# A change to a kernel

A Trainium2 kernel in raw Bass. Each change is traced through the code before it is run; then its result is given, and at the end why.

## The inputs

From the reference program:

~~~python
D_MODEL = 1024
BATCH = 1
SEQ = 4096
DEPTH = 1
DEC_BATCH = 8
DEC_SEQ = 16
PAST_LEN = 1024
CHUNK = 64
SSD_WIDTH = D_MODEL // 2
SSD_HEAD_DIM = 64
SSD_HEADS = SSD_WIDTH // SSD_HEAD_DIM
SSD_GROUPS = 2
SSD_HEADS_PER_GROUP = SSD_HEADS // SSD_GROUPS
SSD_STATE = 128
CONV_WIDTH = 4
CONV_DIM = SSD_WIDTH + 2 * SSD_GROUPS * SSD_STATE
GMLP_WIDTH = D_MODEL - SSD_WIDTH
GMLP_GROUPS = 8
GMLP_GROUP_DIM = GMLP_WIDTH // GMLP_GROUPS
GMLP_CHUNK = 128
IN_PROJ = SSD_WIDTH + CONV_DIM + SSD_HEADS + 2 * GMLP_WIDTH
N_EXPERT_GROUPS = 4
EXPERTS_PER_GROUP = 8
N_EXPERTS = N_EXPERT_GROUPS * EXPERTS_PER_GROUP
TOP_K_IN_GROUP = 2
D_EXPERT = 256
MOE_BLOCK = 128
EPS = 1e-6
kernel_name = "hybrid_ssd_gmlp_hmoe_stream_step"
~~~

The reference program's inputs, by name, type and shape:

~~~text
x_prompt: float32 [1, 4096, 1024]
x_sample: float32 [8, 16, 1024]
cache_conv: float32 [1, 8, 3, 1024]
state_ssm: float32 [1, 8, 8, 64, 128]
norm1_g: float32 [1, 1024]
w_in: float32 [1, 1024, 2568]
conv_w: float32 [1, 4, 1024]
conv_b: float32 [1, 1024]
dt_bias: float32 [1, 8]
a_log: float32 [1, 8]
d_skip: float32 [1, 8]
ssm_norm_g: float32 [1, 512]
ln_v_g: float32 [1, 512]
ln_v_b: float32 [1, 512]
w_spatial: float32 [1, 8, 128, 128]
b_spatial: float32 [1, 8, 128]
w_out: float32 [1, 1024, 1024]
norm2_g: float32 [1, 1024]
w_router_group: float32 [1, 1024, 4]
b_router_group: float32 [1, 4]
w_router_expert: float32 [1, 1024, 32]
b_router_expert: float32 [1, 32]
w_gate: float32 [1, 32, 1024, 256]
w_up: float32 [1, 32, 1024, 256]
w_down: float32 [1, 32, 256, 1024]
final_norm_g: float32 [1024]
~~~

## The kernel

This version passes the check below. Parts that the changes do not touch are left out, as marked.

~~~python
from contextlib import ExitStack
import concourse.bass as bass
from concourse import mybir
F32 = mybir.dt.float32
I32 = mybir.dt.int32
U32 = mybir.dt.uint32
ALU = mybir.AluOpType
ACT = mybir.ActivationFunctionType
AX = mybir.AxisListType
P = 128
D = 1024
KD = D // P
SEQ = 4096
NP = SEQ // P
NT = NP + 1
T = NT * P
SB, SL = 8, 16
H, HD = 8, 64
G, N = 2, 128
W = H * HD
CD = W + 2 * G * N
CB = CD // P
CW = 4
INP = W + CD + H + 2 * W
COL_Z, COL_X, COL_DT, COL_GU, COL_GV = 0, W, W + CD, W + CD + H, W + CD + H + W
NG, EG = 4, 8
NE = NG * EG
DE = 256
NR = NG + NE
R_G1, R_CBIAS, R_CW = 0, KD, KD + CB
R_BSP = R_CW + CW * CB
R_SG = R_BSP + H
R_BSS = R_SG + W // P
NROW = R_BSS + H
N_CONST = 5 + SB + 3 + 2 + 3 + 2
NBLK = 2 * T // P + NE
EPS = 1e-6
ARTANH = (2.000000007681758, 0.6666632164140268, 0.40024595229739224, 0.27965157758356346, 0.28157778304302755)
BIG = 1e30
class Steps:
    def __init__(self, eng, sem, fence=lambda n, k: None):
        self.eng, self.sem, self.base, self.n, self.fence = eng, sem, 0, 0, fence
    def inc(self, ins):
        self.n += 1
        ins.then_inc(self.sem, 1)
    def wait(self):
        self.eng.wait_ge(self.sem, self.base + self.n)
        self.fence(self.base, 0)
    def link(self, ins):
        self.inc(ins)
        self.wait()
    def loop_begin(self, per_turn):
        self.before, self.per_turn = self.base + self.n, per_turn
    def loop_at(self, turn):
        self.base, self.n = turn * self.per_turn + self.before, 0
    def loop_end(self, turns):
        assert self.n == self.per_turn, (self.n, self.per_turn)
        self.base, self.n = self.before + turns * self.per_turn, 0
def after(eng, sem, n):
    if isinstance(n, int) and n <= 0:
        return
    eng.wait_ge(sem, n)
DVE_TURN, POOL_TURN = 102, 32
def build(nc, x_prompt, x_sample, cache_conv, state_ssm, norm1_g, w_in, conv_w, conv_b, dt_bias, a_log,
# ... lines 65 to 68 left out
    with ctx:
        def sb(name, shape, dt=F32):
            return ctx.enter_context(nc.sbuf_tensor(name, shape, dt))
        def ps(name, shape):
            return ctx.enter_context(nc.psum_tensor(name, shape, F32))
        def sem(name):
            return ctx.enter_context(nc.semaphore(name))
        x2_d = nc.dram_tensor("x2_rows", [T, D], F32).ap()
        h2_d = nc.dram_tensor("h2_rows", [T, D], F32).ap()
        ys_d = nc.dram_tensor("expert_rows", [NBLK * P, D], F32).ap()
        slot_d = nc.dram_tensor("slot_tokens", [NE * T, 1], I32).ap()
        ARENA = KD * INP
        arena = sb("arena", [P, ARENA])
# ... lines 82 to 115 left out
        zz = [sb("zz", [P, W])] * 2
# ... lines 117 to 131 left out
        dtw = sb("dtw", [P, 8, H])
# ... lines 133 to 157 left out
        PB = [ps(f"PB{u}", [P, 512]) for u in range(2)]
        TB = [ps(f"TB{u}", [P, 4, P]) for u in range(2)]
        SS = ps("SS", [P, 2, 512])
        YB = ps("YB", [P, 512])
        MB = ps("MB", [P, 512])
        dt_p, acs_p, tot_p = MB[:, 0:H], MB[:, H:2 * H], MB[:, 2 * H:3 * H]
# ... lines 164 to 188 left out
        smp_cache_loaded, smp_st_loaded, smp_ws_loaded = sem("smp_cache_loaded"), sem("smp_st_loaded"), sem("smp_ws_loaded")
# ... lines 190 to 203 left out
        def at_tile(tiles, t):
            if isinstance(t, int):
                return tiles[t, :, :]
            return tiles[bass.ds(t, 1), :, :].rearrange("a p d -> (a p) d")
        def input_tile(t):
            if isinstance(t, int) and t == NP:
                return x_sample.rearrange("b l d -> (b l) d")
            return at_tile(x_tiles, t)
        used = [0]
        def take(n):
            used[0] += n
            assert used[0] <= ARENA, used[0]
            return arena[:, used[0] - n:used[0]]
        CMW = SB * (P + SL)
# ... lines 218 to 228 left out
        WSLOT = KD * 2 * DE + 2 * D
        SLOT = [take(WSLOT) for _ in range(2)]
# ... lines 231 to 241 left out
        def half(b):
            return slice(4 * b, 4 * b + 4)
        def flat(ap):
            return ap.rearrange("p a b -> p (a b)")
        class Turn:
            def __init__(self, j, u):
                self.j, self.u = j, u
                self.i = 2 * j + u
                n = self.i if isinstance(self.i, int) else None
                self.first, self.sample, self.end = n == 0, n == NP, n == NT
                self.prev = not self.first
                self.next, self.next2, self.next3 = (n is None or n + k <= NP for k in (1, 2, 3))
# ... lines 254 to 268 left out
        def transpose8(pe, src, waits, done):
            for b in range(2):
                for sm, n in waits(b):
                    after(pe, s[sm], n)
                for k in range(4):
                    mm = nc.tensor.transpose(TB[b][:, k, :], src(4 * b + k), ident[:])
                mm.then_inc(s[done], 1)
        def block_of(t):
            return lambda c: t[:, c * P:(c + 1) * P]
        def project(pe, u, out, col, n, done, waits):
            for sm, v in waits:
                pe.wait_ge(s[sm], v)
            for k in range(KD):
                mm = nc.tensor.matmul(out, hT[u][:, k, :], w_in_sb[:, k, col:col + n], start=k == 0, stop=k == KD - 1)
            mm.then_inc(s[done], 1)
        def pe_turn(pe, tn):
# ... lines 285 to 303 left out
            for b in range(2):
                mm = nc.tensor.matmul(SS[:, b, :], tot[:], flat(dec[:, half(b), :]), start=True, stop=True)
            mm.then_inc(s["bcast_done"], 1)
            if tn.next:
                project(pe, v, PB[0][:, :], COL_X, 512, "proj0",
                        [("xT_out", 2 * (i + 2)), ("gu_out", 1) if tn.first else ("x2_half", 2 * i - 1)])
            if tn.prev:
                pe.wait_ge(s["h2_ready"], i)
                transpose8(pe, block_of(h2), lambda b: [("xbcT_out", 2 * i + 1 + b)], "h2T_full")
            pe.wait_ge(s["xc_ready"], i + 1)
            after(pe, s["dec_ready"], i)
            pe.wait_ge(s["ein_ready"], i + 1)
            for g in range(G):
                mm = nc.tensor.matmul(cb_p[:, g * P:(g + 1) * P], xc[:, 4 + g, :], xc[:, 6 + g, :], start=True, stop=True)
            mm.then_inc(s["cb_done"], 1)
            for b in range(2):
                pe.wait_ge(*((s["xbcT_out"], 1 + b) if tn.first else (s["h2T_out"], 2 * i - 1 + b)))
                for k in range(4 - 2 * b):
                    mm = nc.tensor.transpose(TB[b][:, k, :], xc[:, 4 * b + k, :], ident[:])
                mm.then_inc(s["xb_full"], 1)
            if tn.next:
                project(pe, v, PB[1][:, :], COL_X + 512, 512, "proj1",
                        [("z_out", 1) if tn.first else ("x2_half", 2 * i)])
            if tn.prev:
                pe_router(pe, i)
            pe.wait_ge(s["v_ready"], i + 1)
            pe.wait_ge(*((s["xbc0_out"], i + 2) if tn.next else (s["x2_half"], 2 * i - 1)))
            if tn.first:
                pe.wait_ge(s["ws_out"], 2)
            ws = wsT_s if tn.sample else wsT
            for h in range(H):
                c = slice(h * HD, (h + 1) * HD)
# ... lines 336 to 352 left out
                    c = slice(g * 256, (g + 1) * 256)
                    mm = nc.tensor.matmul(SS[:, 1, c], btok[:, g * N:(g + 1) * N], xw[:, c], start=True, stop=True)
                mm.then_inc(s["states_done"], 1)
            if tn.next:
                project(pe, v, PB[1][:, :], COL_GV, 512, "proj_gv", [("xbc1_out", i + 2)])
            if tn.prev:
                pe_rank(pe, i, tn.sample)
            if tn.next:
                project(pe, v, PB[0][:, :], COL_GU, 512, "proj_gu", [("ycat_hi", i + 1)])
                project(pe, v, dt_p, COL_DT, H, "dt_done", [("cb_read", 1) if tn.first else ("rank_read", i)])
            if tn.next2:
                pe.wait_ge(s["x_scaled"], i + 3)
                transpose8(pe, block_of(x_in[u]), lambda b: [("xb_out", 2 * i + 1 + b)], "xT_full")
            pe.wait_ge(s["ycat_ready"], i + 1)
            transpose8(pe, block_of(ycat),
                       lambda b: [("xT_out", 2 * i + 5 + b) if tn.next2 else ("xb_out", 2 * i + 1 + b)], "ycT_full")
            if tn.next:
                project(pe, v, PB[1][:, :], COL_Z, 512, "proj_z", [("gv_out", i + 2)])
            pe.wait_ge(s["ycT_out"], 2 * (i + 1))
            if tn.first:
                pe.wait_ge(s["w_scaled"], 2)
            for b in range(2):
                if tn.next:
                    pe.wait_ge(s[("gu_out", "z_out")[b]], i + 2)
                else:
                    pe.wait_ge(*((s["ycat_hi"], i + 1) if b == 0 else (s["x2_half"], 2 * i)))
                for k in range(KD):
                    mm = nc.tensor.matmul(PB[b][:, :], tT[:, k, :], w_out_sb[:, k, b * 512:(b + 1) * 512],
                                          start=k == 0, stop=k == KD - 1)
                mm.then_inc(s[f"out{b}"], 1)
        def pe_router(pe, i):
            pe.wait_ge(s["h2T_out"], 2 * i)
            pe.wait_ge(*((s["rank_read"], NP) if isinstance(i, int) and i == NT else (s["cb_read"], i + 1)))
            for k in range(KD):
                mm = nc.tensor.matmul(lg_p, tT[:, k, :], wr_sb[:, k, :], start=k == 0, stop=k == KD - 1)
            mm.then_inc(s["logits_done"], 1)
        def pe_rank(pe, i, after_decay=False):
            pe.wait_ge(s["pick_ready"], i)
            if after_decay:
                pe.wait_ge(s["smp_dec_out"], 1)
            nc.tensor.matmul(rk_p, stri[:], oh[:, 2, :], start=True, stop=True)
            nc.tensor.matmul(cnt_p, ones[:], oh[:, 2, :], start=True, stop=True).then_inc(s["rank_done"], 1)
        def pe_sample_setup(pe):
            pe.wait_ge(smp_cache_loaded, 16)
            pe.wait_ge(s["state_ready"], NP + 1)
            R = SB * (CW - 1)
            for c in range(CB):
# ... lines 400 to 405 left out
            for q in range(SB):
                pe.wait_ge(*((s["smp_ws_out"], q + 1) if q < 2 else (s["smp_st_out"], q - 1)))
                for k in range(4):
                    mm = nc.tensor.transpose(TB[q % 2][:, k, :], st_old[:, q, k, :], ident[:])
                mm.then_inc(s["smp_st_T"], 1)
        def pe_sample_states(pe):
            pe.wait_ge(s["smp_masks"], 3)
            pe.wait_ge(s["smp_st_out"], SB)
            pe.wait_ge(s["seg_done"], NP + 1)
            for g in range(G):
                for q in range(SB):
                    mm = nc.tensor.matmul(SS[:, 0, g * 256:(g + 1) * 256], cmask[:, g, q * P:(q + 1) * P],
                                          st_T[:, q, g * 256:(g + 1) * 256], start=q == 0, stop=q == SB - 1)
            mm.then_inc(s["yoff_done"], 1)
            pe.wait_ge(s["lg_read"], NP)
            for b in range(4):
                mm = nc.tensor.matmul(sd_p[:, b * SB:(b + 1) * SB], adt_e[:, b * P:(b + 1) * P], row_s[:], start=True, stop=True)
# ... lines 423 to 427 left out
        def pe_end(pe, tn):
            pe.wait_ge(s["h2_ready"], NT)
            transpose8(pe, block_of(h2), lambda b: [("ycT_out", 2 * NT - 1 + b)], "h2T_full")
            pe_router(pe, NT)
            pe_rank(pe, NT)
            for k in range(4):
                mm = nc.tensor.transpose(YB[:, k * P:(k + 1) * P], state[:, k * P:(k + 1) * P], ident[:])
                if k == 0:
                    mm.then_inc(s["dn_full"], 1)
            mm.then_inc(s["stateT_full"], 1)
# ... lines 438 to 459 left out
        def act_turn(act, tn):
# ... lines 461 to 468 left out
                act.wait_ge(s["xbcT_full"], 2 * i + 1 + b)
                if tn.sample:
                    for k in range(4):
                        ins = nc.scalar.activation(xT_s[:, 4 * b + k, :, CW - 1:],
                                                   TB[b][:, k, :].rearrange("p (q l) -> p q l", q=SB), ACT.Copy)
                else:
                    act.wait_ge(s["halo_saved"], i + 1)
                    ins = nc.scalar.activation(xT[:, half(b), CW - 1:], TB[b][:, :, :], ACT.Copy)
                ins.then_inc(s["xbcT_out"], 1)
            act.wait_ge(s["z_out"], i + 1)
            nc.scalar.activation(zz[u][:, :], zz[u][:, :], ACT.Silu).then_inc(s["zs_ready"], 1)
            if tn.next:
                act.wait_ge(s["proj0"], i + 2)
                if isinstance(i, int) and i == NP - 1:
                    act.wait_ge(convp_stored, 16)
                nc.scalar.activation(xbc[:, 0:512], PB[0][:, :], ACT.Copy).then_inc(s["xbc0_out"], 1)
            act.wait_ge(s["conv_done"], i + 1)
            nc.scalar.activation(xc[:, :, :], xc[:, :, :], ACT.Silu).then_inc(s["xc_ready"], 1)
            act.wait_ge(s["ein_ready"], i + 1)
            act.wait_ge(s["state_ready"], i + 1)
            nc.scalar.activation(e_out[:, :], e_in[:, :], ACT.Exp).then_inc(s["eout_ready"], 1)
            act.wait_ge(s["seg_done"], i + 1)
            nc.scalar.activation(dec[:, :, :], dec[:, :, :], ACT.Exp).then_inc(s["decay_ready"], 1)
            if tn.prev:
                act_h2T(act, i)
            act.wait_ge(s["xb_full"], 2 * i + 1)
            after(act, s["gated_ready"], i)
            nc.scalar.activation(xtok[:, :], flat(TB[0][:, :, :]), ACT.Copy).then_inc(s["xb_out"], 1)
            act.wait_ge(s["xb_full"], 2 * i + 2)
            after(act, s["states_done"], i)
            nc.scalar.activation(btok[:, :], flat(TB[1][:, 0:2, :]), ACT.Copy).then_inc(s["xb_out"], 1)
            if tn.next:
                act.wait_ge(s["proj1"], i + 2)
                nc.scalar.activation(xbc[:, 512:], PB[1][:, :], ACT.Copy).then_inc(s["xbc1_out"], 1)
            if tn.prev:
                act.wait_ge(s["gexin_ready"], i)
                nc.scalar.activation(gexo[:, :], gex[:, :], ACT.Exp).then_inc(s["gexout_ready"], 1)
            if tn.next2:
                act_xsq(act, j + 1, u)
            if tn.sample:
                act.wait_ge(s["smp_dec_full"], 1)
                nc.scalar.activation(st_dec, sd_p, ACT.Exp).then_inc(s["smp_dec_out"], 1)
            act.wait_ge(s["gated_ready"], i + 1)
            for g in range(G):
# ... lines 513 to 515 left out
            if tn.next:
                act.wait_ge(s["proj_gv"], i + 2)
                act.wait_ge(s["mixed_done"], i + 1)
                nc.scalar.activation(gv[:, :], PB[1][:, :], ACT.Gelu_apprx_tanh).then_inc(s["gv_out"], 1)
                act.wait_ge(s["proj_gu"], i + 2)
                nc.scalar.activation(gu[v][:, :], PB[0][:, :], ACT.Gelu_apprx_tanh).then_inc(s["gu_out"], 1)
            if tn.next2:
                act_xT(act, i + 2, u)
            if tn.next:
                act.wait_ge(s["dtneg_ready"], i + 2)
                nc.scalar.activation(dtw[:, 2, :], dtw[:, 1, :], ACT.Exp).then_inc(s["dtexp_ready"], 1)
            for b in range(2):
                act.wait_ge(s["ycT_full"], 2 * i + 1 + b)
                after(act, s["logits_done"], i)
                nc.scalar.activation(tT[:, half(b), :], TB[b][:, :, :], ACT.Copy).then_inc(s["ycT_out"], 1)
            if tn.next:
                act.wait_ge(s["proj_z"], i + 2)
                nc.scalar.activation(zz[v][:, :], PB[1][:, :], ACT.Copy).then_inc(s["z_out"], 1)
            act.wait_ge(s["x2_half"], 2 * (i + 1))
            after(act, h2_stored, 16 * i)
            after(act, s["h2T_full"], 2 * i)
            nc.scalar.activation(h2[:, :], x_res[u][:, :], ACT.Square, accum_out=sq[:, 1:2]).then_inc(s["x2sq_ready"], 1)
        def act_xsq(act, j, u):
            act.wait_ge(x_loaded[u], 16 * (j + 1))
            nc.scalar.activation(flat(hT[u][:, :, :]), x_in[u][:, :], ACT.Square, accum_out=sq[:, 0:1]).then_inc(s["xsq_ready"], 1)
        def act_xT(act, t, u):
            for b in range(2):
                act.wait_ge(s["xT_full"], 2 * t + 1 + b)
                nc.scalar.activation(hT[u][:, half(b), :], TB[b][:, :, :], ACT.Copy).then_inc(s["xT_out"], 1)
        def act_h2T(act, i):
            for b in range(2):
                act.wait_ge(s["h2T_full"], 2 * i - 1 + b)
                nc.scalar.activation(tT[:, half(b), :], TB[b][:, :, :], ACT.Copy).then_inc(s["h2T_out"], 1)
        def act_sample_setup(act):
            R = SB * (CW - 1)
            act.wait_ge(s["smp_cache_T"], 1)
            for b in range(2):
                for k in range(4):
                    ins = nc.scalar.activation(xT_s[:, 4 * b + k, :, 0:CW - 1],
                                               SS[:, b, k * R:(k + 1) * R].rearrange("p (q l) -> p q l", q=SB), ACT.Copy)
                ins.then_inc(s["smp_cache_out"], 1)
            for q in range(SB):
                act.wait_ge(s["smp_st_T"], q + 1)
                nc.scalar.activation(st_T[:, q, :], flat(TB[q % 2][:, :, :]), ACT.Copy).then_inc(s["smp_st_out"], 1)
        def act_end(act):
            act_h2T(act, NT)
            act.wait_ge(s["gexin_ready"], NT)
            nc.scalar.activation(gexo[:, :], gex[:, :], ACT.Exp).then_inc(s["gexout_ready"], 1)
            act.wait_ge(s["stateT_full"], 1)
            nc.scalar.activation(tmp[:, :], YB[:, :], ACT.Copy).then_inc(s["stateT_out"], 1)
        def act_phase1(act):
            act.wait_ge(const_loaded, 16 * N_CONST)
            nc.scalar.activation(aneg_b[:, :], alog_b, ACT.Exp).then_inc(s["eout_a"], 1)
            for u in range(2):
                if u == 1:
# ... lines 571 to 573 left out
            act.wait_ge(s["proj0"], 1)
            nc.scalar.activation(xbc[:, 0:512], PB[0][:, :], ACT.Copy).then_inc(s["xbc0_out"], 1)
            act.wait_ge(s["proj1"], 1)
            nc.scalar.activation(xbc[:, 512:], PB[1][:, :], ACT.Copy).then_inc(s["xbc1_out"], 1)
            act.wait_ge(s["proj_gu"], 1)
            nc.scalar.activation(gu[0][:, :], PB[0][:, :], ACT.Gelu_apprx_tanh).then_inc(s["gu_out"], 1)
            act.wait_ge(s["proj_gv"], 1)
            nc.scalar.activation(gv[:, :], PB[1][:, :], ACT.Gelu_apprx_tanh).then_inc(s["gv_out"], 1)
            act.wait_ge(s["dtneg_ready"], 1)
            nc.scalar.activation(dtw[:, 2, :], dtw[:, 1, :], ACT.Exp).then_inc(s["dtexp_ready"], 1)
            act.wait_ge(s["proj_z"], 1)
            nc.scalar.activation(zz[0][:, :], PB[1][:, :], ACT.Copy).then_inc(s["z_out"], 1)
            over_tiles(act, lambda tn: act_turn(act, tn))
        V = nc.vector
        def per_head(ap):
            return ap.rearrange("p (h a) -> p h a", a=1).broadcast_to([P, H, HD])
        def heads(ap):
            return ap.rearrange("p (h d) -> p h d", h=H)
        def dve_turn(dve, st, tn):
            i, j, u = tn.i, tn.j, tn.u
            v = 1 - u
            if tn.end:
                dve_route(dve, st, NT)
                dve_slots(dve, st, NT)
                return
            if tn.sample:
                for b in range(2):
                    dve.wait_ge(s["smp_ws_T"], b + 1)
                    V.tensor_tensor(wsT_s[:, half(b), :], TB[b][:, :, :], over(tri_s, 4), ALU.mult).then_inc(s["smp_ws_out"], 1)
            dve.wait_ge(s["xbcT_out"], 2 * (i + 1))
            tap = cols[:, R_CW:R_CW + CW * CB].rearrange("p (w b) -> p w b", w=CW)
            for w in range(CW - 1, -1, -1):
                for c in range(CB):
                    if tn.sample:
                        src, dst = xT_s[:, c, :, w:w + SL], xc[:, c, :].rearrange("p (q l) -> p q l", q=SB)
                    else:
                        src, dst = xT[:, c, w:w + P], xc[:, c, :]
                    if w == CW - 1:
                        ins = V.tensor_scalar(dst, src, tap[:, w, c:c + 1], cols[:, R_CBIAS + c:R_CBIAS + c + 1], ALU.mult, ALU.add)
                    else:
                        ins = V.scalar_tensor_tensor(out=dst, in0=src, scalar=tap[:, w, c:c + 1], in1=dst, op0=ALU.mult, op1=ALU.add)
                if w > 0:
                    st.link(ins)
            ins.then_inc(s["conv_done"], 1)
            dve.wait_ge(s["conv_done"], i + 1)
            V.tensor_copy(xT[:, :, 0:CW - 1], xT[:, :, P:]).then_inc(s["halo_saved"], 1)
            dve.wait_ge(s["acs_done"], i + 1)
            st.link(V.tensor_copy(e_in[:, 0:2 * H], MB[:, H:3 * H]))
            V.tensor_tensor(e_in[:, 2 * H:], e_in[:, H:2 * H], e_in[:, 0:H], ALU.subtract).then_inc(s["ein_ready"], 1)
            dve.wait_ge(s["bcast_done"], i + 1)
            for h in range(H):
                a = e_in[:, h:h + 1]
                ins = V.tensor_scalar(dec[:, h, :], SS[:, h // 4, (h % 4) * P:(h % 4 + 1) * P], a, a, ALU.min, ALU.subtract)
            ins.then_inc(s["seg_done"], 1)
            dve.wait_ge(s["cb_done"], i + 1)
            V.tensor_tensor(cbm[:, :, :], cb_p.rearrange("p (g t) -> p g t", g=G),
                            over(tri_s if tn.sample else tri, G), ALU.mult).then_inc(s["cb_read"], 1)
            dve.wait_ge(s["cb_read"], i + 1)
            dve.wait_ge(s["decay_ready"], i + 1)
            for g in range(G):
# ... lines 634 to 657 left out
            dve.wait_ge(s["zs_ready"], i + 1)
            V.tensor_tensor(yb[:, :], yb[:, :], zz[u][:, :], ALU.mult).then_inc(s["gated_ready"], 1)
            if tn.sample:
                dve_sample_states(dve, st)
# ... lines 662 to 664 left out
                V.tensor_tensor(state[:, :], state[:, :], SS[:, 1, :], ALU.add).then_inc(s["state_ready"], 1)
            if tn.prev:
                dve_slots(dve, st, i)
            dve.wait_ge(s["yr_ready"], i + 1)
            for g in range(G):
                c = slice(g * 256, (g + 1) * 256)
                ins = V.tensor_scalar(ycat[:, c], yb[:, c], rs[:, 2 + g:3 + g], None, ALU.mult)
            ins.then_inc(s["ycat_ready"], 1)
            if tn.next:
                dve_dt(dve, st, i + 1)
                dve_v(dve, st, i + 1)
            dve.wait_ge(res_loaded[u], 16 * (j + 1))
            for b in range(2):
                c = slice(b * 512, (b + 1) * 512)
                dve.wait_ge(s[f"out{b}"], i + 1)
                V.tensor_tensor(x_res[u][:, c], x_res[u][:, c], PB[b][:, :], ALU.add).then_inc(s["x2_half"], 1)
            dve.wait_ge(s["x2_half"], 2 * (i + 1))
            dve.wait_ge(s["x2r_ready"], i + 1)
            V.scalar_tensor_tensor(out=h2[:, :], in0=x_res[u][:, :], scalar=rs[:, 1:2], in1=g2_b[:, :],
                                   op0=ALU.mult, op1=ALU.mult).then_inc(s["h2_ready"], 1)
        def over(mask, n):
            return mask[:, :].rearrange("p (a t) -> p a t", a=1).broadcast_to([P, n, P])
        def dve_scale_x(dve, t, u):
            dve.wait_ge(s["xr_ready"], t + 1)
            V.tensor_scalar(x_in[u][:, :], x_in[u][:, :], rs[:, 0:1], None, ALU.mult).then_inc(s["x_scaled"], 1)
        def dve_v(dve, st, t):
            dve.wait_ge(s["gv_out"], t + 1)
            st.inc(V.bn_stats(bn6[:, :], gv[:, :]))
            st.wait()
            if not isinstance(t, int):
                V.memset(spare[:, 3:4], 0.0)
            V.bn_aggr(mv[:, :], bn6[:, :]).then_inc(s["bn_ready"], 1)
            dve.wait_ge(s["vr_ready"], t + 1)
            st.link(V.tensor_scalar(gv[:, :], gv[:, :], mv[:, 0:1], rs[:, 4:5], ALU.subtract, ALU.mult))
            st.link(V.tensor_tensor(gv[:, :], gv[:, :], lng_b[:, :], ALU.mult))
            V.tensor_tensor(gv[:, :], gv[:, :], lnb_b[:, :], ALU.add).then_inc(s["v_ready"], 1)
        def dve_dt(dve, st, t):
            dve.wait_ge(s["dt_done"], t + 1)
            V.tensor_tensor(dtw[:, 0, :], dt_p, dtb_b, ALU.add).then_inc(s["dt_read"], 1)
            dve.wait_ge(s["dt_read"], t + 1)
            V.scalar_tensor_tensor(out=dtw[:, 1, :], in0=dtw[:, 0, :], scalar=-1.0, in1=dtw[:, 0, :],
                                   op0=ALU.mult, op1=ALU.min).then_inc(s["dtneg_ready"], 1)
            dve.wait_ge(s["dtexp_ready"], t + 1)
            st.link(V.tensor_scalar(dtw[:, 3, :], dtw[:, 2, :], 2.0, None, ALU.add))
            V.reciprocal(dtw[:, 4, :], dtw[:, 3, :]).then_inc(s["dtrec_ready"], 1)
        def first_max(st, src, n, iota, best, key, work, onehot):
            st.link(V.tensor_reduce(best, src, AX.X, ALU.max))
            st.link(V.tensor_scalar(work, src, best, None, ALU.is_equal))
            st.link(V.tensor_tensor(work, work, iota, ALU.mult))
            st.link(V.tensor_reduce(key, work, AX.X, ALU.min))
            st.link(V.tensor_scalar(onehot, iota, key, None, ALU.is_equal))
        def dve_route(dve, st, i):
            dve.wait_ge(s["logits_done"], i)
            V.tensor_tensor(lgs[:, :], lg_p, rb_b[:, :], ALU.add).then_inc(s["lg_read"], 1)
            dve.wait_ge(s["lg_read"], i)
            gbest, gkey, b1, k1, b2, k2 = (rt[:, c:c + 1] for c in range(6))
            gone = rt[:, 12:16]
            first_max(st, lgs[:, 0:NG], NG, iota_g[:, :], gbest, gkey, eqt[:, 0:NG], gone)
            st.inc(V.tensor_scalar(gex[:, 0:NG], lgs[:, 0:NG], gbest, None, ALU.subtract))
            st.link(V.tensor_scalar(gone, gone, -1.0, BIG, ALU.add, ALU.mult))
            st.link(V.tensor_tensor(em[:, :].rearrange("p (g e) -> p g e", g=NG), lgs[:, NG:].rearrange("p (g e) -> p g e", g=NG),
                                    gone.rearrange("p (g a) -> p g a", a=1).broadcast_to([P, NG, EG]), ALU.add))
            first_max(st, em[:, :], NE, iota_e[:, :], b1, k1, eqt[:, :], oh[:, 0, :])
            st.link(V.scalar_tensor_tensor(out=em[:, :], in0=oh[:, 0, :], scalar=-4.0 * BIG, in1=em[:, :], op0=ALU.mult, op1=ALU.add))
            first_max(st, em[:, :], NE, iota_e[:, :], b2, k2, eqt[:, :], oh[:, 1, :])
            V.tensor_tensor(gex[:, NG:], b2, b1, ALU.subtract).then_inc(s["gexin_ready"], 1)
            V.tensor_tensor(oh[:, 2, :], oh[:, 0, :], oh[:, 1, :], ALU.add).then_inc(s["pick_ready"], 1)
        def dve_slots(dve, st, i):
            k1, k2 = rt[:, 3:4], rt[:, 5:6]
            ssum, den, w1, w2, p1, p2 = (rt[:, c:c + 1] for c in range(6, 12))
            dve.wait_ge(s["gexout_ready"], i)
            st.link(V.tensor_reduce(ssum, gexo[:, 0:NG], AX.X, ALU.add))
            st.link(V.tensor_scalar(den, gexo[:, NG:], 1.0, ssum, ALU.add, ALU.mult))
            st.link(V.reciprocal(w1, den))
            st.inc(V.tensor_tensor(w2, w1, gexo[:, NG:], ALU.mult))
            dve.wait_ge(s["rank_done"], i)
            st.link(V.tensor_tensor(rk[:, :], rk_p, carry[:, :], ALU.add))
            V.tensor_tensor(carry[:, :], carry[:, :], cnt_p, ALU.add).then_inc(s["rank_read"], 1)
            for k, p in ((0, p1), (1, p2)):
                st.link(V.tensor_tensor(eqt[:, :], oh[:, k, :], rk[:, :], ALU.mult))
                st.link(V.tensor_reduce(p, eqt[:, :], AX.X, ALU.add))
            sl = rt[:, 0:3]
            st.inc(V.scalar_tensor_tensor(out=rt[:, 0:1], in0=k1, scalar=float(T), in1=p1, op0=ALU.mult, op1=ALU.add))
            st.link(V.scalar_tensor_tensor(out=rt[:, 1:2], in0=k2, scalar=float(T), in1=p2, op0=ALU.mult, op1=ALU.add))
            after(dve, scattered, 32 * (i - 1))
            st.inc(V.tensor_scalar(slots[:, 0:2], rt[:, 0:2], float(NE * T), None, ALU.add))
            st.inc(V.tensor_copy(slots[:, 2:3], tok_id[:, :]))
            pk = picks[:, bass.ds(i - 1, 1), :].rearrange("p a c -> p (a c)") if not isinstance(i, int) else picks[:, i - 1, :]
            st.inc(V.tensor_copy(pk[:, 0:1], k1))
            st.inc(V.tensor_copy(pk[:, 1:2], k2))
            st.inc(V.tensor_copy(pk[:, 2:4], rt[:, 10:12]))
            st.inc(V.tensor_copy(pk[:, 4:6], rt[:, 8:10]))
            st.wait()
            V.tensor_scalar(tok_id[:, :], tok_id[:, :], float(P), None, ALU.add).then_inc(s["slots_ready"], 1)
            dve.wait_ge(s["slots_ready"], i)
# ... lines 760 to 772 left out
        def dve_sample_states(dve, st):
            dve.wait_ge(s["smp_dec_out"], 1)
            for n in range(8):
                b, w = n // 2, n % 2
                o = st_old[:, half(w), b, :]
                d = st_dec[:, b * SB + 4 * w:b * SB + 4 * w + 4].rearrange("p (q a) -> p q a", a=1).broadcast_to([P, 4, N])
                dve.wait_ge(s["states_done"], NP + 1 + n)
                st.link(V.tensor_tensor(o, o, d, ALU.mult))
                V.tensor_tensor(o, o, SS[:, 1, :].rearrange("p (q n) -> p q n", q=4), ALU.add).then_inc(s["smp_new"], 1)
        def dve_phase1(dve):
            st = Steps(dve, dve_step)
            V.memset(xT[:, :, 0:CW - 1], 0.0).then_inc(s["halo_saved"], 1)
            st.inc(V.memset(carry[:, :], 0.0))
            V.memset(state[:, :], 0.0).then_inc(s["state_ready"], 1)
# ... lines 787 to 810 left out
        def fence(n, k):
            if not isinstance(n, int):
                nc.gpsimd.tensor_tensor(spare[:, k:k + 1], neg_half[:, 0:1], neg_half[:, 0:1], ALU.mult)
        def root(pool, st, out, in_, scale, n):
            st.link(nc.gpsimd.tensor_scalar(out, in_, scale, EPS, ALU.mult, ALU.add))
            return nc.gpsimd.tensor_tensor(out, out, neg_half[:, 0:n], ALU.pow)
        def pool_turn(pool, st, tn):
            i, j, u = tn.i, tn.j, tn.u
            if tn.end:
                pool_scatter(pool, NT)
                return
            if tn.sample:
                pool.wait_ge(s["proj_z"], NT)
                nc.gpsimd.memset(cmask[:, :, :], 0.0).then_inc(s["smp_zero"], 1)
            if tn.next2:
                pool.wait_ge(s["xsq_ready"], i + 3)
                fence(i, 1)
                root(pool, st, rs[:, 0:1], sq[:, 0:1], 1.0 / D, 1).then_inc(s["xr_ready"], 1)
            pool.wait_ge(s["ysq_ready"], i + 1)
            fence(i, 1)
            root(pool, st, rs[:, 2:4], sq[:, 2:4], 1.0 / 256, 2).then_inc(s["yr_ready"], 1)
            if tn.prev:
                pool_scatter(pool, i)
            if tn.next:
                pool_dt(pool, st, i + 1)
                pool_v(pool, st, i + 1)
            if isinstance(i, int) and i == NP - 1:
                pool.wait_ge(s["proj_z"], NT)
                nc.gpsimd.memset(ws_nat[:, :, :], 0.0).then_inc(s["smp_zero"], 1)
            pool.wait_ge(s["x2sq_ready"], i + 1)
            fence(i, 1)
            root(pool, st, rs[:, 1:2], sq[:, 1:2], 1.0 / D, 1).then_inc(s["x2r_ready"], 1)
        def pool_v(pool, st, t):
            pool.wait_ge(s["bn_ready"], t + 1)
            fence(t, 1)
            root(pool, st, rs[:, 4:5], mv[:, 1:2], 1.0, 1).then_inc(s["vr_ready"], 1)
        def pool_dt(pool, st, t):
            g = nc.gpsimd
            pool.wait_ge(s["dtrec_ready"], t + 1)
            after(pool, s["xw_ready"], t)
            r, r2, a = dtw[:, 5, :], dtw[:, 6, :], dtw[:, 7, :]
            st.link(g.tensor_tensor(r, dtw[:, 2, :], dtw[:, 4, :], ALU.mult))
            st.link(g.tensor_tensor(r2, r, r, ALU.mult))
            st.link(g.tensor_scalar(a, r2, ARTANH[4], ARTANH[3], ALU.mult, ALU.add))
            for k in (2, 1, 0):
                st.link(g.tensor_tensor(a, a, r2, ALU.mult))
                st.link(g.tensor_scalar(a, a, ARTANH[k], None, ALU.add))
            st.inc(g.tensor_scalar(dtw[:, 3, :], dtw[:, 0, :], 0.0, None, ALU.max))
            st.link(g.tensor_tensor(a, a, r, ALU.mult))
            st.link(g.tensor_tensor(dt_t[:, :], a, dtw[:, 3, :], ALU.add))
            g.tensor_tensor(adt[:, :], dt_t[:, :], aneg_b[:, :], ALU.mult).then_inc(s["dt_ready"], 1)
            pool.wait_ge(s["dt_ready"], t + 1)
            after(pool, s["ydiag_done"], t)
            mask = tri_s if isinstance(t, int) and t == NP else tri
            g.tensor_tensor(dec[:, :, :], over(mask, H), adt[:, :].rearrange("p (h a) -> p h a", a=1).broadcast_to([P, H, P]),
                            ALU.mult).then_inc(s["trid_ready"], 1)
        def pool_scatter(pool, i):
            pool.wait_ge(s["slots_ready"], i)
            fence(i, 2)
            if isinstance(i, int) and i == 1:
                pool.wait_ge(slots_zeroed, 16 * 8)
            for k in range(2):
                nc.gpsimd.indirect_dma_start(out=slot_d[:, :], out_offset=bass.IndirectOffsetOnAxis(ap=slots[:, k:k + 1], axis=0),
                                             in_=slots[:, 2:3], in_offset=None).then_inc(scattered, 16)
# ... lines 875 to 877 left out
            def select(out, in_, op, fill, base, pattern, mult):
                st.link(g.affine_select(out=out, in_=in_, compare_op=op, fill=fill, base=base, pattern=pattern,
                                        channel_multiplier=mult))
# ... lines 881 to 911 left out
        def sp_turn(sp, tn):
# ... lines 913 to 918 left out
                sp.wait_ge(s["h2_ready"], i)
                sp.dma_start(at_tile(x2_tiles, i - 1), x_res[v][:, :]).then_inc(x2_stored, 16)
                sp.dma_start(at_tile(h2_tiles, i - 1), h2[:, :]).then_inc(h2_stored, 16)
            if tn.next:
                after(sp, x2_stored, 16 * i)
                sp.dma_start(x_res[v][:, :], input_tile(i + 1)).then_inc(res_loaded[v], 16)
            if isinstance(i, int) and i == NP - 1:
                sp.wait_ge(s["xbc1_out"], NP)
                sp.dma_start(conv_prompt[0, 0, :, :], xbc[P - CW + 1:, :]).then_inc(convp_stored, 16)
                sp.wait_ge(s["proj_z"], NT)
                sp.dma_start(cache_sb[0:SB * (CW - 1), :], cache_conv.rearrange("a q l c -> (a q l) c")).then_inc(smp_cache_loaded, 16)
                sp.dma_start(st_old, state_ssm.rearrange("a q (b h) d n -> (h d) (a q) b n", b=4)).then_inc(smp_st_loaded, 16)
                sp.wait_ge(s["smp_zero"], 1)
                for q in range(SB):
                    c = slice(q * SL, (q + 1) * SL)
                    sp.dma_start(ws_nat[c, :, c], w_spatial[0, :, 0:SL, 0:SL].rearrange("h t s -> t h s")).then_inc(smp_ws_loaded, 16)
            if tn.sample:
                sp.wait_ge(s["xbc1_out"], NT)
                for k in range(CW - 1):
                    sp.dma_start(conv_sample[0, :, k, :], xbc[SL - CW + 1 + k::SL, :]).then_inc(convs_stored, 16)
                sp.wait_ge(s["v_ready"], NT)
                sp.dma_start(gmlp_v_sample.rearrange("a q l c -> (a q l) c"), gv[:, :]).then_inc(vs_stored, 16)
# ... lines 941 to 949 left out
            def row(dst, src):
                sp.dma_start(dst, src).then_inc(const_loaded, 16)
                count[0] += 1
# ... lines 953 to 982 left out
        TAB_OFF, TAB_SLOT, TAB_WAIT = 0, 1, 2
# ... lines 984 to 986 left out
        def over_blocks(eng, turn):
            turn(0, 0, False)
            turn(0, 1, False)
            last = NBLK // 2 - 1
            with eng.Fori(1, last) as j:
                turn(j, 0, False)
                turn(j, 1, False)
            turn(last, 0, False)
            turn(last, 1, True)
# ... lines 996 to 1004 left out
            def over_b(x):
                return x.rearrange("p (a e) -> p a e", a=1).broadcast_to(shape)
            def over_e(x):
                return x.rearrange("p (b a) -> p b a", a=1).broadcast_to(shape)
# ... lines 1009 to 1024 left out
            def over_t(x):
                return x.rearrange("p (a e) -> p a e", a=1).broadcast_to(shape2)
# ... lines 1027 to 1034 left out
            def load(e, slot):
                w = SLOT[slot]
                gup = w[:, 0:KD * 2 * DE].rearrange("p (k n) -> p k n", k=KD)
                dn = w[:, KD * 2 * DE:].rearrange("p (k n) -> p k n", k=2)
                def of(x):
                    return x[0, e, :, :] if isinstance(e, int) else x[0, bass.ds(e, 1), :, :].rearrange("a k n -> (a k) n")
                sp.dma_start(gup[:, :, 0:DE], of(w_gate).rearrange("(k p) n -> p k n", p=P)).then_inc(w_loaded, 16)
                sp.dma_start(gup[:, :, DE:], of(w_up).rearrange("(k p) n -> p k n", p=P)).then_inc(w_loaded, 16)
                sp.dma_start(dn, of(w_down).rearrange("(k p) n -> p k n", p=P)).then_inc(w_loaded, 16)
# ... lines 1044 to 1060 left out
            def numbers(b, u, j):
                off = pool.value_load(tab[0:1, TAB_OFF, bass.ds(b, 1)], min_val=0, max_val=(NE - 1) * T + T - P)
                pool.dma_start(idx[u][:, :], slot_d[bass.ds(off, P), :]).then_inc(idx_loaded[u], 16)
            def turn(j, u, last):
                b = 2 * j + u
                if not last:
                    numbers(b + 1, 1 - u, j)
                pool.wait_ge(idx_loaded[u], 16 * (j + 1))
                after(pool, s["gx_T"], 2 * (b - 1))
                after(pool, s["fenced"], b)
                nc.gpsimd.tensor_tensor(spare[:, 1:2], neg_half[:, 0:1], neg_half[:, 0:1], ALU.mult).then_inc(s["fenced"], 1)
                nc.gpsimd.indirect_dma_start(out=x_in[u][:, :], out_offset=None, in_=h2_d[:, :],
                                             in_offset=bass.IndirectOffsetOnAxis(ap=idx[u][:, 0:1], axis=0)).then_inc(gathered[u], 16)
                pool.wait_ge(gathered[u], 16 * (j + 1))
            numbers(0, 0, 0)
            over_blocks(pool, turn)
        def pe_rows(pe, u, j):
            b = 2 * j + u
            pe.wait_ge(gathered[u], 16 * (j + 1))
            for k in range(2):
                after(pe, s[f"gx_out{k}"], b)
                for c in range(4):
                    x = x_in[u][:, (4 * k + c) * P:(4 * k + c + 1) * P]
                    mm = nc.tensor.transpose(TB[k][:, c, :], x, ident[:])
                mm.then_inc(s["gx_T"], 1)
        def pe_gate_up(pe, u, j):
            b = 2 * j + u
            slot = pe.value_load(tab[0:1, TAB_SLOT, bass.ds(b, 1)], min_val=0, max_val=WSLOT)
            ready = pe.value_load(tab[0:1, TAB_WAIT, bass.ds(b, 1)], min_val=48, max_val=48 * NE)
            pe.wait_ge(w_loaded, ready)
            for k in range(2):
                pe.wait_ge(s[f"gx_out{k}"], b + 1)
            after(pe, s["hb_ready"], b - 1)
            for k in range(KD):
                mm = nc.tensor.matmul(PB[u][:, :], hT[u][:, k, :], arena[:, bass.ds(slot + k * 2 * DE, 2 * DE)],
                                      start=k == 0, stop=k == KD - 1)
            mm.then_inc(s["gu_full"], 1)
# ... lines 1098 to 1126 left out
        def act_phase2(act):
            act.wait_ge(x2_stored, 16 * NT)
            def rows0(b, u):
                act.wait_ge(s["gx_T"], 2 * b + 1)
                after(act, s["gu_full"], b - 1)
                nc.scalar.activation(hT[u][:, half(0), :], TB[0][:, :, :], ACT.Copy).then_inc(s["gx_out0"], 1)
            def turn(j, u, last):
                b = 2 * j + u
# ... lines 1135 to 1137 left out
                after(act, s["hb_ready"], b - 1)
                nc.scalar.activation(silu_g[u], PB[u][:, 0:DE], ACT.Silu).then_inc(s["silu_out"], 1)
                act.wait_ge(s["hbT_full"], b + 1)
                after(act, s["dn_full"], b + 1)
                nc.scalar.activation(hTb, YBv, ACT.Copy).then_inc(s["hbT_out"], 1)
                act.wait_ge(s["dn_full"], b + 2)
                after(act, ys_stored[u], 16 * j)
                nc.scalar.activation(x_res[u][:, 0:512], SS[:, 0, :], ACT.Copy).then_inc(s["dn_out0"], 1)
                act.wait_ge(s["dn_out1"], b + 1)
                act.wait_ge(s["dn_out0"], b + 1)
# ... lines 1148 to 1150 left out
        def dve_phase2(dve):
            def rows1(b, u):
                dve.wait_ge(s["gx_T"], 2 * b + 2)
                after(dve, s["gu_full"], b - 1)
                V.tensor_copy(hT[u][:, half(1), :], TB[1][:, :, :]).then_inc(s["gx_out1"], 1)
            def turn(j, u, last):
                b = 2 * j + u
                if not last:
                    rows1(b + 1, 1 - u)
                dve.wait_ge(s["silu_out"], b + 1)
                after(dve, s["hbT_full"], b - 1)
                V.tensor_tensor(hb2[u], silu_g[u], PB[u][:, DE:], ALU.mult).then_inc(s["hb_ready"], 1)
                dve.wait_ge(s["dn_full"], b + 2)
                after(dve, ys_stored[u], 16 * j)
                V.tensor_copy(x_res[u][:, 512:], SS[:, 1, :]).then_inc(s["dn_out1"], 1)
# ... lines 1166 to 1168 left out
        def over_out(eng, turn):
            turn(0, 0)
            turn(0, 1)
            with eng.Fori(1, NP // 2) as j:
                turn(j, 0)
                turn(j, 1)
            turn(NP // 2, 0)
# ... lines 1176 to 1181 left out
            def turn(j, u):
                t = 2 * j + u
                sp.wait_ge(s["fin_out"], t + 1)
                known = isinstance(t, int)
                out = y_sample.rearrange("b l d -> (b l) d") if known and t == NP else at_tile(y_tiles, t)
                sp.dma_start(out, fin_o[u]).then_inc(fy_stored[u], 16)
                if not known or t + 2 <= NP:
                    sp.dma_start(x_in[u][:, :], at_tile(x2_tiles, t + 2)).then_inc(fx_loaded[u], 16)
# ... lines 1190 to 1203 left out
            def turn(j, u):
                t = 2 * j + u
                pool.wait_ge(s["fin_idx"], t + 1)
                after(pool, s["fin_out"], t - 1)
                fence(t, 2)
                for k in range(2):
                    nc.gpsimd.indirect_dma_start(out=y_row[u][k], out_offset=None, in_=ys_d[:, :],
                                                 in_offset=bass.IndirectOffsetOnAxis(ap=fidx[u][:, k:k + 1], axis=0)).then_inc(fy_gathered[u], 16)
                if isinstance(t, int) and t == 0:
                    return
                pool_r(t - 1)
            def pool_r(t):
                pool.wait_ge(s["fin_sq"], t + 1)
                fence(t, 1)
                nc.gpsimd.tensor_scalar(rs[:, 0:1], sq[:, 0:1], 1.0 / D, EPS, ALU.mult, ALU.add).then_inc(pool_fin, 1)
                pool.wait_ge(pool_fin, t + 1)
                nc.gpsimd.tensor_tensor(rs[:, 0:1], rs[:, 0:1], neg_half[:, 0:1], ALU.pow).then_inc(s["fin_r"], 1)
            over_out(pool, turn)
            pool_r(NP)
        def act_phase3(act):
            def turn(j, u):
                t = 2 * j + u
                act.wait_ge(fin_add, t + 1)
                nc.scalar.activation(fin_s, x_in[u][:, :], ACT.Square, accum_out=sq[:, 0:1]).then_inc(s["fin_sq"], 1)
                act.wait_ge(s["fin_sq"], t + 1)
            over_out(act, turn)
# ... lines 1230 to 1263 left out
        def _(pe):
            pe_phase1(pe)
            pe_phase2(pe)
        @block.scalar
        def _(act):
            act_phase1(act)
            act_phase2(act)
            act_phase3(act)
        @block.vector
        def _(dve):
            st = dve_phase1(dve)
            dve_tables(dve, st)
            dve_phase2(dve)
            dve_phase3(dve)
        @block.gpsimd
        def _(pool):
            st = pool_phase1(pool)
            pool_phase2(pool)
            pool_phase3(pool, st)
        @block.sync
        def _(sp):
            sp_phase1(sp)
            sp_phase2(sp)
            sp_phase3(sp)
_INS = ["x_prompt", "x_sample", "cache_conv", "state_ssm", "norm1_g", "w_in", "conv_w", "conv_b", "dt_bias", "a_log",
# ... lines 1289 to 1291 left out
_OUTS = [(1, SEQ, D), (SB, SL, D), (1, 1, CW - 1, CD), (1, 1, H, HD, N), (1, SB, CW - 1, CD), (1, SB, H, HD, N),
         (1, SB, SL, W)]
def kernel(**inputs):
# ... lines 1295 to 1299 left out
    for name in _INS:
        a = _np.ascontiguousarray(inputs[name])
        arrays[f"in_{name}"] = a
        args.append(nc.dram_tensor(f"in_{name}", a.shape, mybir.dt.from_np(a.dtype), kind="ExternalInput").ap())
    for i, shape in enumerate(_OUTS):
        args.append(nc.dram_tensor(f"out_{i}", shape, F32, kind="ExternalOutput").ap())
# ... lines 1306 to 1309 left out
~~~

## The check

Each version is built for the chip and then run in the instruction-level simulator with its race detector on. The run must end, and the outputs must be finite and agree with the reference within bounds. A version can fail by a data race, a semaphore race, a deadlock, NaN or inf, wrong values, a read of memory that it has not written, or a refusal by the build. The simulator fills memory that was never written with NaN and refuses most reads of bytes that still belong to an earlier tile. The race detector takes semaphore waits and drains, with what follows from them, as order. Queue order serves between TensorE's matmuls and transposes, except in the row-tile case below; on another engine it does not order a compute instruction's write after an earlier compute instruction's read, whatever the distance. It also counts as data races, when nothing orders them, two engines on one PSUM bank and 32-partition quadrant, reads included; two matmuls from different row tiles of one tiling mode into one bank and quadrant; and two Pool instructions in which different Q7 cores both read or both write the same 16 partitions, the cores being counted from each operand's start partition. A wait on an engine's compute instruction covers its earlier compute instructions. Most reads of SBUF or PSUM bytes last written under another tensor's name are refused, padding included.

## Change 1, to the kernel above

~~~diff
--- before.py
+++ after.py
@@ -310,6 +310,9 @@
             if tn.prev:
                 pe.wait_ge(s["h2_ready"], i)
                 transpose8(pe, block_of(h2), lambda b: [("xbcT_out", 2 * i + 1 + b)], "h2T_full")
+            if tn.next:
+                project(pe, v, PB[1][:, :], COL_X + 512, 512, "proj1",
+                        [("z_out", 1) if tn.first else ("x2_half", 2 * i)])
             pe.wait_ge(s["xc_ready"], i + 1)
             after(pe, s["dec_ready"], i)
             pe.wait_ge(s["ein_ready"], i + 1)
@@ -321,9 +324,6 @@
                 for k in range(4 - 2 * b):
                     mm = nc.tensor.transpose(TB[b][:, k, :], xc[:, 4 * b + k, :], ident[:])
                 mm.then_inc(s["xb_full"], 1)
-            if tn.next:
-                project(pe, v, PB[1][:, :], COL_X + 512, 512, "proj1",
-                        [("z_out", 1) if tn.first else ("x2_half", 2 * i)])
             if tn.prev:
                 pe_router(pe, i)
             pe.wait_ge(s["v_ready"], i + 1)
@@ -359,15 +359,16 @@
                 pe_rank(pe, i, tn.sample)
             if tn.next:
                 project(pe, v, PB[0][:, :], COL_GU, 512, "proj_gu", [("ycat_hi", i + 1)])
-                project(pe, v, dt_p, COL_DT, H, "dt_done", [("cb_read", 1) if tn.first else ("rank_read", i)])
             if tn.next2:
                 pe.wait_ge(s["x_scaled"], i + 3)
                 transpose8(pe, block_of(x_in[u]), lambda b: [("xb_out", 2 * i + 1 + b)], "xT_full")
+            if tn.next:
+                project(pe, v, PB[1][:, :], COL_Z, 512, "proj_z", [("gv_out", i + 2)])
             pe.wait_ge(s["ycat_ready"], i + 1)
             transpose8(pe, block_of(ycat),
                        lambda b: [("xT_out", 2 * i + 5 + b) if tn.next2 else ("xb_out", 2 * i + 1 + b)], "ycT_full")
             if tn.next:
-                project(pe, v, PB[1][:, :], COL_Z, 512, "proj_z", [("gv_out", i + 2)])
+                project(pe, v, dt_p, COL_DT, H, "dt_done", [("cb_read", 1) if tn.first else ("rank_read", i)])
             pe.wait_ge(s["ycT_out"], 2 * (i + 1))
             if tn.first:
                 pe.wait_ge(s["w_scaled"], 2)
@@ -475,6 +476,8 @@
                     act.wait_ge(s["halo_saved"], i + 1)
                     ins = nc.scalar.activation(xT[:, half(b), CW - 1:], TB[b][:, :, :], ACT.Copy)
                 ins.then_inc(s["xbcT_out"], 1)
+            if tn.prev:
+                act_x2sq(act, i - 1, j - 1 + u, v)
             act.wait_ge(s["z_out"], i + 1)
             nc.scalar.activation(zz[u][:, :], zz[u][:, :], ACT.Silu).then_inc(s["zs_ready"], 1)
             if tn.next:
@@ -522,15 +525,16 @@
             if tn.next2:
                 act_xT(act, i + 2, u)
             if tn.next:
-                act.wait_ge(s["dtneg_ready"], i + 2)
-                nc.scalar.activation(dtw[:, 2, :], dtw[:, 1, :], ACT.Exp).then_inc(s["dtexp_ready"], 1)
+                act.wait_ge(s["proj_z"], i + 2)
+                nc.scalar.activation(zz[v][:, :], PB[1][:, :], ACT.Copy).then_inc(s["z_out"], 1)
             for b in range(2):
                 act.wait_ge(s["ycT_full"], 2 * i + 1 + b)
                 after(act, s["logits_done"], i)
                 nc.scalar.activation(tT[:, half(b), :], TB[b][:, :, :], ACT.Copy).then_inc(s["ycT_out"], 1)
             if tn.next:
-                act.wait_ge(s["proj_z"], i + 2)
-                nc.scalar.activation(zz[v][:, :], PB[1][:, :], ACT.Copy).then_inc(s["z_out"], 1)
+                act.wait_ge(s["dtneg_ready"], i + 2)
+                nc.scalar.activation(dtw[:, 2, :], dtw[:, 1, :], ACT.Exp).then_inc(s["dtexp_ready"], 1)
+        def act_x2sq(act, i, j, u):
             act.wait_ge(s["x2_half"], 2 * (i + 1))
             after(act, h2_stored, 16 * i)
             after(act, s["h2T_full"], 2 * i)
@@ -558,6 +562,7 @@
                 act.wait_ge(s["smp_st_T"], q + 1)
                 nc.scalar.activation(st_T[:, q, :], flat(TB[q % 2][:, :, :]), ACT.Copy).then_inc(s["smp_st_out"], 1)
         def act_end(act):
+            act_x2sq(act, NP, NP // 2, NP % 2)
             act_h2T(act, NT)
             act.wait_ge(s["gexin_ready"], NT)
             nc.scalar.activation(gexo[:, :], gex[:, :], ACT.Exp).then_inc(s["gexout_ready"], 1)
@@ -593,6 +598,7 @@
             i, j, u = tn.i, tn.j, tn.u
             v = 1 - u
             if tn.end:
+                dve_h2(dve, NP, NP % 2)
                 dve_route(dve, st, NT)
                 dve_slots(dve, st, NT)
                 return
@@ -614,6 +620,8 @@
                         ins = V.scalar_tensor_tensor(out=dst, in0=src, scalar=tap[:, w, c:c + 1], in1=dst, op0=ALU.mult, op1=ALU.add)
                 if w > 0:
                     st.link(ins)
+                if w == CW - 1 and tn.prev:
+                    dve_h2(dve, i - 1, v)
             ins.then_inc(s["conv_done"], 1)
             dve.wait_ge(s["conv_done"], i + 1)
             V.tensor_copy(xT[:, :, 0:CW - 1], xT[:, :, P:]).then_inc(s["halo_saved"], 1)
@@ -671,13 +679,14 @@
                 ins = V.tensor_scalar(ycat[:, c], yb[:, c], rs[:, 2 + g:3 + g], None, ALU.mult)
             ins.then_inc(s["ycat_ready"], 1)
             if tn.next:
+                dve_v(dve, st, i + 1)
                 dve_dt(dve, st, i + 1)
-                dve_v(dve, st, i + 1)
             dve.wait_ge(res_loaded[u], 16 * (j + 1))
             for b in range(2):
                 c = slice(b * 512, (b + 1) * 512)
                 dve.wait_ge(s[f"out{b}"], i + 1)
                 V.tensor_tensor(x_res[u][:, c], x_res[u][:, c], PB[b][:, :], ALU.add).then_inc(s["x2_half"], 1)
+        def dve_h2(dve, i, u):
             dve.wait_ge(s["x2_half"], 2 * (i + 1))
             dve.wait_ge(s["x2r_ready"], i + 1)
             V.scalar_tensor_tensor(out=h2[:, :], in0=x_res[u][:, :], scalar=rs[:, 1:2], in1=g2_b[:, :],
@@ -832,8 +841,8 @@
             if tn.prev:
                 pool_scatter(pool, i)
             if tn.next:
+                pool_v(pool, st, i + 1)
                 pool_dt(pool, st, i + 1)
-                pool_v(pool, st, i + 1)
             if isinstance(i, int) and i == NP - 1:
                 pool.wait_ge(s["proj_z"], NT)
                 nc.gpsimd.memset(ws_nat[:, :, :], 0.0).then_inc(s["smp_zero"], 1)
~~~

### Trace

1. Hunks in order:
- PE: `proj1` (PB[1], hT[v]) moves ahead of the cb matmuls.
- PE: `proj_z` (PB[1]) moves ahead of the ycat transposes; the `dt_done` projection (dt_p in MB) moves behind them, so it follows `proj_z`.
- ACT: the squaring of x2 (h2, sq[:,1:2]) for tile i-1 runs in turn i after the `xbcT_out` copies; the z copy goes before the tT copies and the dt Exp after them; `act_end` gains the last squaring.
- DVE: `dve_h2` for tile i-1 runs after the first convolution tap of turn i, and at the end; `dve_v` precedes `dve_dt`.
- Pool: `pool_v` precedes `pool_dt`.

2. `proj1`. Does PB[1] still have a reader? The wait is `x2_half` 2i (`z_out` 1 in the first turn). At i=5, 10 means that DVE has read out1 of tile 4. hT[v] was already covered by `xT_out` 2(i+2) before `proj0`, earlier on PE. The next write, `proj_gv`, waits `xbc1_out` i+2. This closes.

3. Squaring and h2. At turn i=1, ACT waits `x2_half` 2, `h2_stored` 0, `h2T_full` 0. At i=5 it waits 10, 64, 8: h2 of tile 3 is stored and transposed before the junk square of tile 4 lands. Pool at the end of turn 4 waits `x2sq_ready` 5, which ACT makes in turn 5 after `xbcT_full`. Can that be a cycle? Pool's `pool_dt` and `trid_ready` for tile 5 are issued before that wait, so PE's printed needs from Pool are met; the head of the PE turn, lines 285 to 303, is left out. DVE reaches `dve_h2` after the first tap, needing `xbcT_out` 10, which ACT has incremented before the squaring. PE asks `h2_ready` 5 later. No cycle appears in the printed lines.
sq[:,1:2] is rewritten only after `x2_half` 2(i+1), which follows DVE's wait on the previous `x2r_ready`, hence Pool's read. Likewise rs[:,1:2] is rewritten only after that later squaring, behind DVE's read in `dve_h2`.

4. z and dt order. ACT writes zz (one buffer, `[sb("zz", [P, W])] * 2`) after `gated_ready` i+1, waited earlier in the turn, so the gating read is done. PE's ycat transposes need `xT_out` 2i+5+b, made by `act_xT` before ACT's `proj_z` wait. ACT then makes `ycT_out` and only afterwards waits `dtneg_ready`; PE issues dt after the transposes. DVE runs `dve_v` first, Pool `pool_v` first: they agree, and no deadlock follows. No `st` step is added or removed, so DVE_TURN and POOL_TURN keep their counts.

5. `proj_z` as a signal. Who else waits on it? In turn NP-1 = 31, SP does `sp.wait_ge(s["proj_z"], NT)` (33), then loads `cache_sb` and `st_old`. Pool waits it before clearing `ws_nat`, and in the sample turn before `cmask`. Before the change, z for tile 32 was the last projection, so `proj_z` 33 meant that all reads of w_in_sb had finished. Now dt for tile 32 follows it on PE.

6. Which bytes? ARENA is KD * INP = 8 * 2568 = 20544 elements, exactly the w_in weights, and `take` cuts other buffers from that arena. The lines naming the sample buffers' slices (218 to 228) are left out, but `CMW` is set right after `take`, and a load of sample state held back until the last projection of w_in has one visible purpose: reusing these bytes. With the natural [P, KD, INP] view the dt weights are at columns 1536 to 1543 of every 2568-element row. `st_old` has 8 * 4 * 128 = 4096 elements per partition, more than one row, so wherever it is cut from the arena it covers a dt block of some k.

7. Is SP ordered after dt by anything else? Its printed waits in turn 31 are `h2_ready` 31, `x2_stored`, `xbc1_out` 32 and `proj_z` 33. None is issued by or after PE's dt projection for tile 32. An increment on the last z matmul covers earlier PE work, not the later dt matmuls. PE must first wait `ycat_ready` 32 and do eight transposes, while SP may start at once. So SP's DMA write and PE's read of the dt weights have no order; the data can also change dt for the sample tile.

8. Pool's clears: `ws_nat` comes after `pool_dt(32)`, which waits `dtrec_ready` 33, behind `dt_done`. That one is safe. `cmask` is later still. Only SP's loads are exposed.

9. Weighing: loops and counts close, no deadlock is seen. The unordered `st_old` (and perhaps `cache_sb`) DMA against the dt matmul's read of w_in_sb stands on every schedule for the race detector, with wrong values only a possible consequence. The forecast is a data race in turn 31; the unseen arena slices are the remaining doubt.

Verdict before the run: it fails with a data race (chance of passing: 5 in 100).

### Result

The version failed with a data race.

~~~text
RaceCondition: Single-core race (core 0)
WRITE(arena) without proper synchronization with prior op READ(arena) which is PE instruction #4440, but this WRITE is only synchronized with PE instructions through #4431. The current op is SDMA packets on HWDGE queue of SP (qSPDynamicHW) engines 0,1,2,3,4,5,6,7,8,9,10,11,12,13,14,15 (#165 on engine 0).
Prior Instruction I-1546 :  PE Matmult wait:S[rank_read]>=31 out=[dt.float32@MB_set:[[512, 128], [1, 8]]] in=[dt.float32@arena_set+1536:[[20544, 128], [1, 8]], dt.float32@hT0_set:[[1024, 128], [1, 128]]] start_tensor_calc=True stop_tensor_calc=False tile_size=(128, 128) tile_position=(0, 0) 
Current Instruction I-6680 :  SP DMACopy out=[dt.float32@arena_set:[[20544, 128], [128, 32], [1, 128]]] in=[dt.float32@in_state_ssm_set:[[512, 32], [16384, 32], [1, 512]]] queue=qSPDynamicHW mode=Copy oob_is_err=True cce_op=AluOpType.bypass single_packet=False dst_dge_shape=(262144, 4, 512, 32, 1048576, 32, 0, 1) ant_dge_precooked=False  update:S[smp_st_loaded]+=16
~~~

## Trying a fix

Steps 5 to 7 found it: `proj_z` ends at PE #4431; eight ycat transposes later, #4440 reads dt weights at arena+1536, inside the 4096 elements that the `st_old` load writes. SP needs a wait on `dt_done` NT; Pool's clears already follow `dtrec_ready`.

~~~diff
--- before.py
+++ after.py
@@ -935,5 +935,5 @@
                 sp.wait_ge(s["xbc1_out"], NP)
                 sp.dma_start(conv_prompt[0, 0, :, :], xbc[P - CW + 1:, :]).then_inc(convp_stored, 16)
-                sp.wait_ge(s["proj_z"], NT)
+                sp.wait_ge(s["dt_done"], NT)
                 sp.dma_start(cache_sb[0:SB * (CW - 1), :], cache_conv.rearrange("a q l c -> (a q l) c")).then_inc(smp_cache_loaded, 16)
                 sp.dma_start(st_old, state_ssm.rearrange("a q (b h) d n -> (h d) (a q) b n", b=4)).then_inc(smp_st_loaded, 16)
~~~

`dt_done` reaches NT = 33 on the last dt matmul for tile 32, the final read of w_in_sb, so both loads follow every projection. The wait can close no cycle: that projection needs `rank_read` 31 and ycat work, none of it from these loads, and PE asks for the cache only after it. The count and the steps are unchanged. What remains is a fault in the sample turn or the end, which the first run never finished. Chance of passing: 90 in 100.

The patched version passed the check.

The pass confirms that SP's wait on `dt_done` 33 removes the race; the patched version was not run on a chip. The patch cures the fault. It gives up the loads' overlap with the ycat transposes and the dt projection. Issuing dt ahead of z on PE would also serve, but takes back part of the change. The forecast's "PE asks for the cache only after it" guessed at a left-out call; the pass bears it out.

## Why change 1 failed

The deciding rule is in the check and the code: an increment covers its own and earlier PE instructions, not later ones. Before the change, z was the last projection for tile 32, so queue order on PE put every read of the weights under the signal that SP awaits. The Trainium skill's architecture page says engines synchronize only through semaphores, so a chip could overwrite dt weights before they are read (not run).

The trace in hindsight. Step 7 decided it, after steps 5 and 6 had named the signal and the bytes. Step 3 is false in one number: "needing `xbcT_out` 10". At i=5 the wait is `2 * (i + 1)` = 12; ACT's increments to 11 and 12 still precede the squaring, so its conclusion holds. Step 7's list of SP's printed waits in turn 31 leaves out `smp_zero` 1, which does come after dt; SP waits for it only after issuing the `cache_sb` and `st_old` loads, so step 7's conclusion holds too.

Step 6 inferred, without the left-out lines, that `st_old` lies in the arena; the message settles this, at offset 0. Whether `cache_sb` shares bytes with the dt weights stays open: it is not the write named, and the patched version holds it back as well. Step 3 left the head of the PE turn unseen; the patched version's pass shows no deadlock there. Step 8 holds: Pool's waits on `proj_z` stayed as they were, and the check passed.

To carry over. When projections are reordered on PE, find every wait that used the formerly last one as a sign that the weights are dead, above all on a DMA queue that refills the same arena, and check which matmul is now last.
